# A change to a kernel

A Trainium2 kernel in raw Bass. Each change is traced through the code before it is run; then its result is given, and at the end why.

## The inputs

From the reference program:

~~~python
D_MODEL = 2048
BATCH = 1
SEQ = 256
DEPTH = 1
DEC_BATCH = 8
DEC_SEQ = 8
PAST_LEN = 2048
PAGE_SIZE = 128
N_HEADS = 16
HEAD_DIM = 64
N_KV = 4
GROUP = N_HEADS // N_KV
CMP_LEN = 32
CMP_STRIDE = 16
SEL_BLOCK = 64
SEL_TOP = 16
WINDOW = 512
Q_CHUNK = 64
WIN_QBLK = 128
SSM_WIDTH = D_MODEL // 2
SSM_GROUP = 16
SSM_NGROUPS = SSM_WIDTH // SSM_GROUP
SSM_STATE = 64
D_FF = ((-(-8 * D_MODEL // 3)) + 255) // 256 * 256
Q_COLS = N_HEADS * HEAD_DIM
KV_COLS = N_KV * HEAD_DIM
IN_COLS = Q_COLS + 6 * KV_COLS + 3 * N_HEADS + SSM_WIDTH + 2 * D_MODEL
EPS = 1e-6
NEG = -1e30
FORCE_SCORE = 1e4
kernel_name = 'nsa_s5_gated_hybrid_step'
~~~

The reference program's inputs, by name, type and shape:

~~~text
x_prompt: float32 [1, 256, 2048]
x_sample: float32 [8, 8, 2048]
cache_kv: float32 [1, 160, 128, 4, 4, 64]
state_win: float32 [1, 8, 512, 2, 4, 64]
state_ssm_re: float32 [1, 8, 64, 64]
state_ssm_im: float32 [1, 8, 64, 64]
page_table: int32 [8, 16]
g_mix: float32 [1, 2048]
w_in: float32 [1, 2048, 7728]
w_cmp_pe: float32 [1, 2, 32, 64]
w_cmp_pool: float32 [1, 2, 32]
w_cmp_phi: float32 [1, 2, 64, 64]
w_attn_out: float32 [1, 1024, 2048]
ssm_lam_re: float32 [1, 64, 64]
ssm_lam_im: float32 [1, 64, 64]
ssm_log_dt: float32 [1, 64]
ssm_b_re: float32 [1, 64, 64, 16]
ssm_b_im: float32 [1, 64, 64, 16]
ssm_c_re: float32 [1, 64, 16, 64]
ssm_c_im: float32 [1, 64, 16, 64]
ssm_d: float32 [1, 1024]
w_glu: float32 [1, 1024, 4096]
w_out: float32 [1, 2048, 2048]
g_ffn: float32 [1, 2048]
w_gate: float32 [1, 2048, 5632]
w_up: float32 [1, 2048, 5632]
w_down: float32 [1, 5632, 2048]
g_final: float32 [2048]
~~~

## The kernel

This version passes the check below. Parts that the changes do not touch are left out, as marked.

~~~python
from contextlib import ExitStack, contextmanager
import numpy as np
import concourse.bass as bass
from concourse import mybir
F32 = mybir.dt.float32
F32R = mybir.dt.float32r
I32 = mybir.dt.int32
ALU = mybir.AluOpType
ACT = mybir.ActivationFunctionType
AX_X = mybir.AxisListType.X
P = 128
DM = 2048
SEQ = 256
NB, NQ = 8, 8
NT = SEQ + NB * NQ
KT = DM // P
# ... lines 17 to 19 left out
WIN = 512
NG, NS, CH = 64, 64, 16
# ... lines 22 to 27 left out
GH = NG // 2
# ... lines 29 to 35 left out
C_Q, C_KV, C_GT, C_U, C_MG = 0, 1024, 2560, 2608, 3632
# ... lines 37 to 90 left out
_, CAT = small_constants()
CW = max(b for _, b in CAT.values())
def build(nc, ins, outs):
# ... lines 94 to 98 left out
    with ExitStack() as ctx:
        def sb(name, shape, dt=F32):
            return ctx.enter_context(nc.sbuf_tensor(name, shape, dt))
        sems, blocks, used = {}, [0], []
        lasting = ("raw_landed", "hi_ready", "split_ready", "tile_full", "bank_free", "stored", "y_stored", "x_spilled", "half_early", "sg_out", "early_")
        def S(name):
            if name not in sems:
                sems[name] = nc.alloc_semaphore(name if name.startswith(lasting) else f"{name}_{blocks[0]}")
            return sems[name]
# ... lines 108 to 114 left out
        PS = [ctx.enter_context(nc.psum_tensor(f"bank{i}", [P, 512], F32)) for i in range(8)]
        ctx.enter_context(nc.allow_non_contiguous_dma(reason="small parameter tables"))
# ... lines 117 to 129 left out
        rstd = sb("rstd", [P, NT])
# ... lines 131 to 146 left out
        def C(name, rows=P):
# ... lines 148 to 159 left out
        ident = C("ident")
# ... lines 161 to 172 left out
        def load_tile(eng, job, i, s, slot_queue=None):
            eng.wait_ge(S(f"split_ready{s}"), i + (job.base + 1))
# ... lines 175 to 183 left out
        def round_tile(act, job, i, s):
            act.wait_ge(S(f"raw_landed{s}"), i * (16 * job.dmas) + (job.landed + 16 * job.dmas))
            act.wait_ge(S(f"tile_full{s}"), i + (job.base + 1))
            nc.scalar.copy(w_hi[s][:, 0:job.kt * job.width], raw[s][:, 0:job.kt * job.width]).then_inc(S(f"hi_ready{s}"), 1)
        def rest_tile(dve, job, i, s):
            dve.wait_ge(S(f"hi_ready{s}"), i + (job.base + 1))
            nc.vector.tensor_tensor(w_lo[s][:, 0:job.kt * job.width], raw[s][:, 0:job.kt * job.width],
                                    w_hi[s][:, 0:job.kt * job.width].bitcast(F32),
                                    ALU.subtract).then_inc(S(f"split_ready{s}"), 1)
        def multiply(pe, job, i, s, hi, lo, k0=0, each=None, last=None, own=None, sides=None):
            sides = sides or range(job.wide)
            if 0 in sides:
                pe.wait_ge(S(f"split_ready{s}"), i + (job.base + 2))
            if 0 in sides and not (job.joined and s) and own is None:
                pe.wait_ge(S(f"bank_free{s}"), i + (job.base + 1))
# ... lines 199 to 214 left out
        def products(pe, job, hi, lo, k0=0, begun=0):
# ... lines 216 to 218 left out
        def full(eng, job, i, s):
            eng.wait_ge(S(f"tile_full{s}"), i + (job.base + 2))
        def follow(eng, jobs, split, reads, ahead=False):
# ... lines 222 to 255 left out
        job_q = [Job(2, KT, q_job_columns(gp), dmas=2) for gp in range(2)]
        job_u = Job(4, KT, plain(w_in, C_U))
        job_gt = Job(1, 8, halves, joined=True)
        job_kv = Job(6, KT, plain(w_in, C_KV))
# ... lines 260 to 266 left out
        with ExitStack() as alias:
            early = alias.enter_context(nc.sbuf_tensor("early", [P, 2 * KT * NT], F32))
        actr = kept.enter_context(nc.sbuf_tensor("actr", [P, 2, KT, NT], F32R))
        kvT = kept.enter_context(nc.sbuf_tensor("kvT", [P, 12, NT], F32))
        qT = kept.enter_context(nc.sbuf_tensor("qT", [P, 8, NT], F32))
        uT = oT
        UTa_flat = ysT[:, :, :].rearrange("p k n -> p (k n)")
        with ExitStack() as alias:
            alias.enter_context(nc.sbuf_tensor("w1_place", [P, 6 * KT * P], F32))
            raw3 = [alias.enter_context(nc.sbuf_tensor(f"half_raw{r}", [P, 8 * P], F32)) for r in range(3)]
            state_par = alias.enter_context(nc.sbuf_tensor("state_par", [P, 2560], F32))
        with ExitStack() as alias:
# ... lines 279 to 284 stand in the diff
        xrow = take(3 * DM).rearrange("p (t n) -> p t n", t=3)
        gT = take(NT)
        grow = take(P)
        junk = take(1024)
        diag = take(3 * P).rearrange("p (t n) -> p t n", t=3)
        rstdq = take(NT)
# ... lines 291 to 293 left out
        TOK = [P, P, NT - 2 * P]
# ... lines 295 to 297 left out
        class Gates:
            def __init__(self, t0, tiles, early=""):
                self.t0, self.n, self.early = t0, 2 * tiles, early
            def landing(self, n):
                return f"half_early{self.early}{n}" if n < 3 else f"w_landed{n % 3}"
        def half_load(eng, gates, n):
            if n >= 3:
                eng.wait_ge(S("w_split"), n - 2)
            col = C_MG + (gates.t0 + n // 2) * P
            eng.dma_start(raw3[n % 3][:, :].rearrange("p (k c) -> p k c", k=8),
                          w_in[(n % 2) * 1024:(n % 2 + 1) * 1024, col:col + P].rearrange("(k p) c -> p k c", p=P))\
                .then_inc(S(gates.landing(n)), 16)
# ... lines 310 to 314 left out
        lamn = par[:, 512:896].rearrange("p (a n) -> p a n", a=3)
        ldn = par[:, 896:898]
        Bn = par[:, 1024:2048].rearrange("p (r g c) -> p r g c", r=2, g=GH)
        tp = par[:, 2048:2560].rearrange("p (t g) -> p t g", t=16)
        gates = Gates(0, MG_S5, early="_s")
        with program() as block:
# ... lines 321 to 351 left out
            def _(pool):
# ... lines 353 to 367 left out
                for s in range(2):
                    pool.wait_ge(S(f"bank_free{s}"), job_u.base + job_u.n + 1)
# ... lines 370 to 376 left out
            def _(pe):
# ... lines 378 to 380 left out
                nc.tensor.transpose(PS[3][:, 0:48], grow[0:48, :], ident[0:48, 0:48]).then_inc(S("gcol_full"), 1)
                for s in range(2):
                    pe.sem_inc(S(f"tile_full{s}"), 1)
                def turn_x(k):
# ... lines 385 to 387 left out
                    for t in range(3):
                        tr = nc.tensor.transpose(PS[4 + k % 4][:, t * P:(t + 1) * P], xrow[:, t, k * P:(k + 1) * P], ident)
                    tr.then_inc(S("xt_full"), 1)
# ... lines 391 to 394 left out
                pe.wait_ge(S("split_ready0"), job_q[0].base + 2)
                pe.wait_ge(S("bank_free0"), job_q[0].base + 1)
# ... lines 397 to 412 left out
                multiply(pe, job_q[0], 1, 1, actr[:, 0], actr[:, 1], own=3)
                for job in (job_q[1], job_u, job_gt, job_kv):
# ... lines 415 to 417 left out
                for t in range(2):
                    tr = nc.tensor.transpose(PS[4][:, t * 48:(t + 1) * 48], gT[0:48, t * P:(t + 1) * P], ident[0:48, 0:48])
                tr.then_inc(S("gn_full"), 1)
                for br in range(3):
                    sel = C("gatesel", 48)[:, br * P:(br + 1) * P]
                    mm = pe.matmul(PS[5][:, br * 64:(br + 1) * 64], sel, gT[0:48, SEQ:NT], start=True, stop=True)
                mm.then_inc(S("gs_full"), 1)
                pe.wait_ge(S("pool_landed"), 176)
# ... lines 426 to 431 stand in the diff
                act.dma_start(grow[0:KT, :], g_mix[0].rearrange("(k p) -> k p", p=P)).then_inc(S("grow_landed"), 16)
                for b in range(2):
                    act.sem_inc(S(f"bank_free{b}"), 1)
# ... lines 435 to 437 left out
                def turn(ks):
                    for k in ks:
                        act.wait_ge(S("xt_full"), k + 1)
                        if k % 2:
                            nc.scalar.copy(xT[:, k, :], PS[4 + k % 4][:, 0:NT]).then_inc(S("xt_copied"), 1)
# ... lines 443 to 459 left out
                round_tile(act, job_q[0], 1, 1)
                round_tile(act, job_q[1], 0, 0)
# ... lines 462 to 465 left out
                jobs = (job_q[1], job_u, job_gt, job_kv)
                follow(act, jobs, round_tile, (None, None, gate_sigmoid, None), ahead=True)
                act.wait_ge(S("x_spilled"), 16)
                for a, lam in enumerate((lam_re, lam_im)):
                    act.dma_start(lamn[0:GH, a, :], lam[0].rearrange("(g h) p -> g (h p)", h=2)).then_inc(S("lam_landed"), 16)
                act.dma_start(ldn[0:GH, :], log_dt[0].rearrange("(g h) -> g h", h=2)).then_inc(S("lam_landed"), 16)
                for r, b in enumerate((b_re, b_im)):
# ... lines 473 to 478 stand in the diff
            def _(dve):
                V = nc.vector
                for s in range(2):
                    dve.sem_inc(S(f"split_ready{s}"), 1)
# ... lines 483 to 486 left out
                def turn(ks):
                    for k in ks:
# ... lines 489 to 491 left out
                        V.scalar_tensor_tensor(out=actr[:, 1, k, :], in0=PS[4 + k % 4][:, 0:NT], scalar=gcol[:, k:k + 1],
                                               in1=actr[:, 0, k, :].bitcast(F32), op0=ALU.mult, op1=ALU.subtract).then_inc(S("h_ready"), 1)
# ... lines 494 to 511 left out
                V.tensor_scalar(rstdq, PS[7][:, 0:NT], SC, None, ALU.mult).then_inc(S("norm_order"), 1)
                dve.wait_ge(S("norm_order"), 3)
                def scale_in(job, dst, t0, by, own=False):
                    def read(i, s):
                        full(dve, job, i, s)
                        V.tensor_tensor(dst[:, bass.ds(i * 2 + (t0 + s), 1), :].rearrange("p a n -> p (a n)"), PS[2 * i + s if own else s][:, 0:NT],
                                        by, ALU.mult).then_inc(S(f"bank_free{s}"), 1)
                    return read
                def u_in(i, s):
                    full(dve, job_u, i, s)
                    V.tensor_tensor(uT[:, bass.ds(i * 2 + s, 1), :].rearrange("p o n -> p (o n)").rearrange("p (s a) -> p a s", s=L),
                                    PS[s][:, 0:NT].rearrange("p (a s) -> p a s", s=L), rstd[:, :].rearrange("p (a s) -> p a s", s=L),
                                    ALU.mult).then_inc(S(f"bank_free{s}"), 1)
                def gate_scale(i, s):
                    if s:
                        full(dve, job_gt, i, s)
                        V.tensor_tensor(gT[0:48, :], PS[0][0:48, 0:NT], rstd[0:48, :], ALU.mult).then_inc(S("bank_free0"), 1)
                        dve.wait_ge(S("bank_free0"), job_gt.base + 2)
                        dve.sem_inc(S("gates_scaled"), 1)
                        dve.sem_inc(S("bank_free1"), 1)
                first = scale_in(job_q[0], qT, 0, rstdq, own=True)
                first(0, 0)
                first(0, 1)
                first(1, 0)
                rest_tile(dve, job_q[1], 0, 0)
# ... lines 537 to 542 stand in the diff
                for br in range(3):
                    V.tensor_tensor(sq[:, 0, br * 64:(br + 1) * 64].rearrange("p (b q) -> p b q", q=NQ),
                                    PS[5][:, br * 64:(br + 1) * 64].rearrange("p (b q) -> p b q", q=NQ),
                                    C("qmask").unsqueeze(1).broadcast_to([P, NB, NQ]), ALU.mult).then_inc(S("gs_masked"), 1)
                dve.wait_ge(S("gs_masked"), 3)
                V.tensor_reduce(gS[:, :, :], sq[:, 0, 0:192].rearrange("p (r b q) -> p r b q", r=3, q=NQ), AX_X, ALU.add)\
                    .then_inc(S("gs_ready"), 1)
                dve.wait_ge(S("pool_landed"), 176)
                dve.wait_ge(S("consts_landed"), 16)
                V.tensor_tensor(poolw[:, :, :, :], pcol.unsqueeze(3).broadcast_to([P, 2, 2, 8]),
# ... lines 553 to 562 stand in the diff
        def half_round(act, gates, n):
            act.wait_ge(S(gates.landing(n)), 16 * max(n // 3, 1))
            if n >= 2:
                act.wait_ge(S("w_used"), n - 1)
            nc.scalar.copy(half_hi[n % 2][:, :], raw3[n % 3][:, :]).then_inc(S("w_rounded"), 1)
        def half_rest(dve, n):
            dve.wait_ge(S("w_rounded"), n + 1)
            nc.vector.tensor_tensor(half_lo[n % 2][:, :], raw3[n % 3][:, :], half_hi[n % 2][:, :].bitcast(F32), ALU.subtract).then_inc(S("w_split"), 1)
        def gate_out(dve, gates, t):
# ... lines 572 to 574 left out
            nc.vector.tensor_tensor(sgb[t % 2], PS[t % 2][:, 0:NT], rstd[:, :], ALU.mult).then_inc(S("gate_read"), 1)
# ... lines 576 to 578 left out
        def dense_pe(pe, gates):
            at = [0]
            def D():
                n = at[0]
                if n == gates.n:
                    return
                at[0] += 1
                pe.wait_ge(S("w_split"), n + 1)
                t, h = n // 2, n % 2
                if h == 0 and t == 1 and gates.t0:
                    pe.wait_ge(S("last_gate_read"), 1)
                if h == 0 and t >= 2:
                    pe.wait_ge(S("gate_read"), t - 1)
                for k in range(8):
                    for m, (w, x) in enumerate(((half_hi, 0), (half_hi, 1), (half_lo, 0))):
                        mm = pe.matmul(PS[t % 2][:, 0:NT], w[h][:, k * P:(k + 1) * P], actr[:, x, 8 * h + k, :],
# ... lines 595 to 603 stand in the diff
                    return
# ... lines 605 to 611 stand in the diff
            return D
# ... lines 613 to 621 stand in the diff
                    return
# ... lines 623 to 629 stand in the diff
        inner = phase.enter_context(ExitStack())
        inner.enter_context(nc.sbuf_tensor("state_par_place", [P, 2560], F32))
        open_arena(inner, "arena2")
        PG = 4
        NPART = GH // PG
        NPAR = GH
# ... lines 636 to 642 left out
        H0 = take_m(2 * NB * GH).rearrange("p (r b g) -> p r b g", r=2, b=NB)
        FinP = take_m(2 * GH).rearrange("p (r g) -> p r g", r=2)
        sc = take_m(3 * 2 * GH).rearrange("p (t r g) -> p t r g", t=3, r=2)
# ... lines 646 to 649 left out
        PK = take(2 * 9 * GH).rearrange("p (r k g) -> p r k g", r=2, k=9)
        NPI = take(9 * GH).rearrange("p (k g) -> p k g", k=9)
        NPR = take(9 * GH).rearrange("p (k g) -> p k g", k=9)
# ... lines 653 to 661 left out
        EB = [take_ys(256).rearrange("p (r s c) -> p r s c", r=2, s=L) for _ in range(4)]
# ... lines 663 to 666 left out
        t1 = t1_flat.rearrange("p (g k c) -> p g k c", g=PG, k=9)
# ... lines 668 to 675 left out
        with program() as block:
            @block.sync
            def _(sp):
                def spread_g(part):
                    sp.wait_ge(S("g_diag"), part + 1)
                    if part >= 2:
                        sp.wait_ge(S("y_full"), 2 * (part - 1))
# ... lines 683 to 688 left out
                for part in range(NPART):
# ... lines 690 to 696 left out
                    if part == FIN_AT:
                        for r, (op, os) in enumerate(((sre_prompt, sre_sample), (sim_prompt, sim_sample))):
# ... lines 699 to 702 left out
                            sp.dma_start(op[0, 0].rearrange("(g h) p -> g (h p)", h=2), stg_fin[0:GH, r, 2, :]).then_inc(S("stored"), 16)
                sp.wait_ge(S("x_spilled"), 16)
            @block.gpsimd
            def _(pool):
                G = nc.gpsimd
                G.memset(Ha[:, 0, :, :], 0.0).then_inc(S("h_zero"), 1)
                pool.wait_ge(S("eb_ready"), GH)
                for b in range(2):
                    nc.gpsimd.memset(Tt[b], 0.0).then_inc(S("t_zero"), 1)
                for part in range(NPART):
                    if part:
                        pool.wait_ge(S("g_diag"), part)
                    for h in range(2):
                        nc.gpsimd.tensor_tensor(dI[0:CH, h], C("chandiag", CH).unsqueeze(1).broadcast_to([CH, PG, CH]),
                                                dcol[0:CH, h, part * PG:(part + 1) * PG].unsqueeze(2).broadcast_to([CH, PG, CH]),
                                                ALU.mult).then_inc(S("d_ready"), 1)
                    pool.wait_ge(S("d_ready"), 2 * part + 2)
                    pool.wait_ge(S("g_copied"), 2 * (part + 1))
# ... lines 721 to 730 stand in the diff
                                                 Cn[:, r, t, :, :].rearrange("p d s -> p (d s)"), ident)
                tr.then_inc(S("ct_full"), 1)
                for r in range(2):
# ... lines 734 to 741 stand in the diff
                    bank = PS[4 + m % 2]
                    pe.wait_ge(S("eb_ready"), m + 1)
                    if m >= 2:
                        pe.wait_ge(S("e_staged"), m - 1)
                    for r in range(2):
                        tr = nc.tensor.transpose(bank[:, r * P:(r + 1) * P], EB[m % 4][:, r].rearrange("p s c -> p (s c)"), ident)
                    tr.then_inc(S("turned"), 1)
# ... lines 749 to 766 left out
                def taps(part):
                    pe.wait_ge(S("q_ready"), part + 1)
                    for u in range(2):
# ... lines 770 to 772 left out
                        for r in range(2):
                            for side in range(2):
                                i = 2 * side + u
                                for h in range(2):
                                    rows, at = slice(h * 64, (h + 1) * 64), 64 * side + 32 * h
# ... lines 778 to 780 left out
                def outputs_of(part):
                    pe.wait_ge(S(f"t_landed{part % 2}"), 128 * (part // 2 + 1))
                    for u in range(2):
# ... lines 784 to 792 left out
                        for r in range(2):
                            for side in range(2):
                                i = 2 * side + u
                                for h in range(2):
                                    rows = slice(h * 64, (h + 1) * 64)
                                    mm = pe.matmul(out[h][side], Ha[rows, :, r, part * PG + i],
                                                   Q[part % 3][rows, r, i, 1:L + 1, :].rearrange("p k c -> p (k c)"), start=False, stop=r == 1)
                        mm.then_inc(S("y_full"), 1)
                def turn_final():
                    pe.wait_ge(S("fin_ready"), 1)
                    pe.wait_ge(S("g_copied"), 2 * NPART)
                    for r in range(2):
                        for t in range(2):
                            nc.tensor.transpose(PS[2 + r][:, t * P:(t + 1) * P], FinS[:, r, 4 * t:4 * t + 4, :].rearrange("p b g -> p (b g)"), ident)
                        nc.tensor.transpose(PS[2 + r][0:GH, 256:384], FinP[:, r, :], ident).then_inc(S("fin_full"), 1)
                pe.wait_ge(S("e_copied"), GH)
# ... lines 809 to 813 left out
                for part in range(NPART):
# ... lines 815 to 817 left out
                    if part + 2 < NPART:
                        taps(part + 2)
                    D()
                    if part == FIN_AT:
# ... lines 822 to 828 stand in the diff
                act.wait_ge(S("arg_ready"), 1)
                nc.scalar.activation(tp[:, 6, :], tp[:, 4, :], ACT.Exp).then_inc(S("mag_ready"), 1)
                act.wait_ge(S("arg_ready"), 2)
                nc.scalar.activation(tp[:, 9, :], tp[:, 7, :], ACT.Sin)
                nc.scalar.activation(tp[:, 10, :], tp[:, 8, :], ACT.Sin).then_inc(S("sin_ready"), 1)
                act.wait_ge(S("ct_full"), 1)
                for r in range(2):
                    for b in range(2):
                        for h in range(2):
                            nc.scalar.copy(Ct[h * 64:(h + 1) * 64, r, b * 16:(b + 1) * 16, :],
                                           PS[4 + 2 * r + b][h * 64:(h + 1) * 64, :].rearrange("p (g h c) -> p g h c", h=2, c=CH)[:, :, h, :])
                act.wait_ge(S("h0_full"), 1)
                nc.scalar.copy(H0.rearrange("p r b g -> p (r b g)"), PS[3][:, :]).then_inc(S("ct_ready"), 1)
# ... lines 842 to 847 left out
                for m in range(GH):
# ... lines 849 to 851 left out
                    nc.scalar.copy(stg[m % 2], PS[4 + m % 2][:, 0:256]).then_inc(S("e_staged"), 1)
# ... lines 853 to 872 left out
                for part in range(NPART):
                    if part >= 2:
                        act.wait_ge(S(f"y_stored{part % 2}"), 32 * (part // 2))
                    for u in range(2):
                        act.wait_ge(S("y_full"), 2 * part + u + 1)
# ... lines 878 to 886 left out
                for n in range(3):
                    act.wait_ge(S("w_split"), gates.n - 2 + n)
                    half_load(act, gates_p, n)
            @block.vector
            def _(dve):
                V = nc.vector
                order = [0]
                def link(ins):
# ... lines 895 to 905 stand in the diff
                V.tensor_tensor(tp[:, 4, :], tp[:, 0, :], tp[:, 3, :], ALU.mult).then_inc(S("arg_ready"), 1)
                link(V.tensor_tensor(tp[:, 5, :], tp[:, 1, :], tp[:, 3, :], ALU.mult))
                link(V.tensor_scalar(tp[:, 7, :], tp[:, 5, :], float(1 / (2 * np.pi)), MAGIC, ALU.mult, ALU.add))
                link(V.tensor_scalar(tp[:, 7, :], tp[:, 7, :], MAGIC, None, ALU.subtract))
# ... lines 910 to 917 left out
                V.tensor_tensor(PK[:, 0, 1, :], tp[:, 6, :], tp[:, 10, :], ALU.mult)
                link(V.tensor_tensor(PK[:, 1, 1, :], tp[:, 6, :], tp[:, 9, :], ALU.mult))
                V.memset(PK[:, 0, 0, :], 1.0)
# ... lines 921 to 931 left out
                link(V.tensor_tensor(tp[:, 12, :], tp[:, 12, :], tp[:, 13, :], ALU.subtract))
                V.tensor_tensor(tp[:, 14, :], tp[:, 10, :], tp[:, 9, :], ALU.mult)
                link(V.tensor_tensor(tp[:, 15, :], tp[:, 12, :], tp[:, 9, :], ALU.mult))
                for k in (1, 2, 4):
                    a, ks = [pw4[:, t, 0:k, :] for t in range(4)], slice(1, k + 1)
                    top_r, top_i = (PK[:, r, k, :].unsqueeze(1).broadcast_to([P, k, GH]) for r in range(2))
                    V.tensor_tensor(a[0], PK[:, 0, ks, :], top_r, ALU.mult)
                    V.tensor_tensor(a[1], PK[:, 1, ks, :], top_i, ALU.mult)
                    V.tensor_tensor(a[2], PK[:, 0, ks, :], top_i, ALU.mult)
                    link(V.tensor_tensor(a[3], PK[:, 1, ks, :], top_r, ALU.mult))
                    V.tensor_tensor(PK[:, 0, k + 1:2 * k + 1, :], a[0], a[1], ALU.subtract)
                    link(V.tensor_tensor(PK[:, 1, k + 1:2 * k + 1, :], a[2], a[3], ALU.add))
                    if k == 2:
# ... lines 945 to 950 stand in the diff
                def make_b(gs):
                    n = gs.stop - gs.start
                    fr, fi = (tp[:, 14 + r, gs].unsqueeze(2).broadcast_to([P, n, CH]) for r in range(2))
                    V.tensor_tensor(Bb[:, 0, gs], Bn[:, 0, gs], fr, ALU.mult)
                    V.tensor_tensor(Bb[:, 1, gs], Bn[:, 1, gs], fr, ALU.mult)
                    V.tensor_tensor(tb[:, 0, gs], Bn[:, 1, gs], fi, ALU.mult)
                    link(V.tensor_tensor(tb[:, 1, gs], Bn[:, 0, gs], fi, ALU.mult))
                    V.tensor_tensor(Bb[:, 0, gs], Bb[:, 0, gs], tb[:, 0, gs], ALU.subtract)
                    link(V.tensor_tensor(Bb[:, 1, gs], Bb[:, 1, gs], tb[:, 1, gs], ALU.add))
                make_b(slice(0, 8))
                D()
                dve.wait_ge(S("ct_ready"), 1)
                def spread_pair(m):
                    v = m % 2
                    bb = Bb[:, :, m, :].unsqueeze(2).broadcast_to([P, 2, L, CH])
                    rk = [RK[:, r, m, :].unsqueeze(1).unsqueeze(3).broadcast_to([P, 2, L, CH]) for r in range(2)]
# ... lines 967 to 969 left out
                        dve.wait_ge(S("eb_ready"), m - 1)
                    V.tensor_tensor(tA[v], bb, rk[0], ALU.mult)
                    V.tensor_tensor(tB[v], bb, rk[1], ALU.mult).then_inc(S("eb_parts"), 1)
# ... lines 973 to 1004 stand in the diff
                dve.wait_ge(S("h_zero"), 1)
                a8r = PK[:, 0, L, :].unsqueeze(1).broadcast_to([P, 2, GH])
                link(V.tensor_copy(Ha[:, NPC:NCH, :, :].rearrange("p b r g -> p r b g"), H0))
                def state_step(state, extra, out):
                    V.tensor_tensor(sc[:, 0], a8r, state, ALU.mult)
                    V.tensor_tensor(sc[:, 1, 0, :], NPI[:, L, :], state[:, 1, :], ALU.mult)
                    link(V.tensor_tensor(sc[:, 1, 1, :], PK[:, 1, L, :], state[:, 0, :], ALU.mult))
# ... lines 1012 to 1017 left out
                dve.sem_inc(S("h_done"), 1)
                D()
                make_q(2)
                def final_states():
                    dve.wait_ge(S("q_ready"), NPART)
# ... lines 1023 to 1031 left out
                    dve.sem_inc(S("fin_ready"), 1)
                def keep_final():
                    for r in range(2):
                        dve.wait_ge(S("fin_full"), r + 1)
                        V.tensor_copy(stg_fin[:, r, 0:2, :], PS[2 + r][:, 0:256].rearrange("p (t n) -> p t n", t=2))
                        V.tensor_copy(stg_fin[0:GH, r, 2, :], PS[2 + r][0:GH, 256:384]).then_inc(S("fin_copied"), 1)
# ... lines 1038 to 1072 left out
        gates = gates_p
# ... lines 1074 to 1098 left out
        with program() as block:
# ... lines 1100 to 1130 left out
            def _(pool):
                nc.gpsimd.memset(Gp, 0.0).then_inc(S("pads_zero"), 1)
                nc.gpsimd.memset(Vbd, 0.0).then_inc(S("pads_zero"), 1)
                nc.gpsimd.tensor_copy(ks[:, 0:2, :], kvT[:, 4:6, SEQ:NT]).then_inc(S("qs_ready"), 1)
                nc.gpsimd.tensor_copy(ks[:, 2:4, :], kvT[:, 8:10, SEQ:NT]).then_inc(S("qs_ready"), 1)
# ... lines 1136 to 1143 left out
                for b in range(NB):
                    for g in range(2):
                        nc.gpsimd.tensor_tensor(qst[b][:, g, :].rearrange("p (h n q) -> p h n q", h=2, n=4),
                                                qT[:, 4 * g:4 * g + 4, SEQ + b * NQ:SEQ + (b + 1) * NQ].unsqueeze(1).broadcast_to([P, 2, 4, NQ]),
                                                C("half").unsqueeze(2).unsqueeze(3).broadcast_to([P, 2, 4, NQ]), ALU.mult).then_inc(S("queries_staged"), 1)
# ... lines 1149 to 1151 left out
                nc.gpsimd.tensor_copy(u_q, qT[:, :, 0:P]).then_inc(S("unit_staged"), 1)
                for br in range(2):
                    nc.gpsimd.tensor_copy(u_k[br], kvT[:, 4 + 4 * br:6 + 4 * br, 0:P]).then_inc(S("unit_staged"), 1)
                pool.wait_ge(S("unit_staged"), 3)
            @block.scalar
            def _(act):
                act.wait_ge(S("last_gate_read"), 1)
                act.dma_start(sg_dram[:, MG_S5 - 1, :], sgb[1]).then_inc(S("sg_out1"), 16)
                for n, (t, c) in enumerate(kv_turns):
                    if n % 2:
                        act.wait_ge(S("turn_full"), n + 1)
                        nc.scalar.copy(kvp[0:TOK[t], t, c * 512:(c + 1) * 512], PS[4 + n % 4][0:TOK[t], :]).then_inc(S("turned_act"), 1)
# ... lines 1164 to 1172 left out
                for qt in range(2):
# ... lines 1174 to 1179 left out
                    nc.scalar.copy(PcT, PS[7][:, :]).then_inc(S("pct_copied"), 1)
# ... lines 1181 to 1204 left out
            def _(pe):
                for n, (t, c) in enumerate(kv_turns):
                    if n >= 4:
                        pe.wait_ge(S(("turned_dve", "turned_act")[n % 2]), n // 2 - 1)
                    for j in range(4):
                        tr = nc.tensor.transpose(PS[4 + n % 4][0:TOK[t], j * P:(j + 1) * P], kvT[:, 4 * c + j, t * P:t * P + TOK[t]], ident)
                    tr.then_inc(S("turn_full"), 1)
# ... lines 1212 to 1229 left out
                for qt in range(2):
# ... lines 1231 to 1240 left out
                    for g in range(4):
                        tr = nc.tensor.transpose(PS[7][:, g * P:(g + 1) * P], Pc[:, 4 * g:4 * g + 4, :].rearrange("p h c -> p (h c)"), ident)
                    tr.then_inc(S("pct_full"), 1)
# ... lines 1244 to 1253 left out
                for n in range(NW + 2):
# ... lines 1255 to 1267 left out
                    if 1 <= n <= NW:
# ... lines 1269 to 1273 left out
                        for kb in range(qt + 1):
                            for h in range(4):
                                tr = nc.tensor.transpose(PS[4 + kb][:, h * P:(h + 1) * P], Sb[m % 2][:, h, kb * P:(kb + 1) * P], ident)
                        tr.then_inc(S("pt_full"), 1)
# ... lines 1278 to 1290 left out
                for c in range(2):
                    for j in range(4):
                        tr = nc.tensor.transpose(PS[2 + c][:, j * P:(j + 1) * P],
                                                 oacc[1][:, 2 * (4 * c + j):2 * (4 * c + j) + 2, :].rearrange("p h d -> p (h d)"), ident)
                    tr.then_inc(S("ot_full"), 1)
            @block.vector
            def _(dve):
                V = nc.vector
                dve.wait_ge(S("sg_out1"), 16 * ((MG_S5 - 1) // 2))
                V.tensor_tensor(sgb[1], PS[1][:, 0:NT], rstd[:, :], ALU.mult).then_inc(S("last_gate_read"), 1)
                order = [0]
                def link(ins):
                    order[0] += 1
                    ins.then_inc(S("p_order"), 1)
                    dve.wait_ge(S("p_order"), order[0])
# ... lines 1306 to 1322 left out
                V.tensor_copy(Gr, Gp[:, 2:4, :].unsqueeze(2).broadcast_to([P, 2, 4, 32])).then_inc(S("pgr_ready"), 1)
# ... lines 1324 to 1329 left out
                for qt in range(2):
# ... lines 1331 to 1340 left out
                    V.tensor_tensor(Sc, Sc, cm.unsqueeze(2).broadcast_to([P, NH, NC_P]), ALU.subtract).then_inc(S("pc_shifted"), 1)
# ... lines 1342 to 1446 left out
        actr = phase.enter_context(nc.sbuf_tensor("act2", [P, 2, KT, NT], F32R))
# ... lines 1448 to 1460 left out
        hi, lo = actr[:, 0], actr[:, 1]
# ... lines 1462 to 1503 left out
        with program() as block:
            @block.sync
            def _(sp):
# ... lines 1507 to 1555 left out
                for t in (0, 2):
                    dst, rows = outputs[t]
                    sp.wait_ge(S("rows_dve"), 1 + t // 2)
                    sp.dma_start(dst, yrow[t][0:rows, :]).then_inc(S("yrow_stored"), 16)
# ... lines 1560 to 1601 left out
            def _(pe):
# ... lines 1603 to 1612 left out
                def turn_and_pool(b, q):
                    for pair in range(2):
                        bank = turn_bank("keys", b, 2 * q + pair)
                        for j in range(2):
                            n = (b * NQUAD + q) * QP + 2 * pair + j
                            page_wait(pe, n)
                            for g in range(2):
                                tr = nc.tensor.transpose(bank[:, (2 * j + g) * P:(2 * j + g + 1) * P],
                                                         held(n // QP)[:, n % QP, 512 + g * P:512 + (g + 1) * P], ident)
                        tr.then_inc(S("turned"), 1)
# ... lines 1623 to 1635 left out
                def turn_pooled(b):
                    bank = turn_bank("pooled", b, 0)
                    pe.wait_ge(S("pooled_kept"), b + 1)
                    for a in range(4):
                        tr = nc.tensor.transpose(bank[:, a * P:(a + 1) * P], pq[:, a * P:(a + 1) * P], ident)
                    tr.then_inc(S("turned"), 1)
# ... lines 1642 to 1649 left out
                def turn_unit(n):
                    bank = turn_bank("u", n, 0)
                    pe.wait_ge(S("u_exp"), n + 1)
                    for h in range(4):
                        tr = nc.tensor.transpose(bank[:, h * P:(h + 1) * P], u_s[n % 2][:, h, :], ident)
                    tr.then_inc(S("turned"), 1)
# ... lines 1656 to 1664 left out
                def turn_prompt(c):
                    bank = turn_bank("o", 0, c)
                    pe.wait_ge(S("u_done"), NU)
                    for j in range(4):
                        tr = nc.tensor.transpose(bank[:, j * P:(j + 1) * P],
                                                 oacc0[:, 2 * (4 * c + j):2 * (4 * c + j) + 2, :].rearrange("p h d -> p (h d)"), ident)
                    tr.then_inc(S("turned"), 1)
# ... lines 1672 to 1687 left out
                def turn_p(k, n):
                    bank = turn_bank("p", k, n)
                    pe.wait_ge(S("p_ready"), 2 * k + (1 if n < 4 else 2))
                    if n < 5:
                        for j in range(4):
                            src = Ss[k % 3][:, (4 * n + j) * P:(4 * n + j + 1) * P] if n < 4 else Sws[k % 2][:, j * P:(j + 1) * P]
                            tr = nc.tensor.transpose(bank[:, j * P:(j + 1) * P], src, ident)
                    else:
                        nc.tensor.transpose(bank[0:NQ, 0:P], Ss[k % 3][:, PAST:PAST + NQ], ident)
                        tr = nc.tensor.transpose(bank[0:NQ, P:2 * P], Sws[k % 2][:, WIN:WIN + NQ], ident)
                    tr.then_inc(S("turned"), 1)
# ... lines 1699 to 1721 left out
                def turn_od(k):
                    pe.wait_ge(S("od_ready"), k + 1)
                    nc.tensor.transpose(PS[5][:, P:2 * P], ods[k % 2].rearrange("p u d -> p (u d)"), ident).then_inc(S("odT_full"), 1)
# ... lines 1725 to 1738 left out
                def turn_recent(m):
# ... lines 1740 to 1743 left out
                    for pair in range(2):
                        bank = turn_bank("window", m, pair)
                        for j in range(2):
                            for g in range(2):
                                tr = nc.tensor.transpose(bank[:, (2 * j + g) * P:(2 * j + g + 1) * P],
# ... lines 1749 to 1775 left out
                def turn_y(n):
# ... lines 1777 to 1780 left out
                    for j in range(4):
                        tr = nc.tensor.transpose(bank[:, j * P:j * P + TOK[t]], yn[0:TOK[t], t, (4 * c + j) * P:(4 * c + j + 1) * P],
# ... lines 1783 to 1922 left out
                def turn_rows(n):
# ... lines 1924 to 1926 left out
                    for t in range(3):
                        for j in range(4):
                            tr = nc.tensor.transpose(PS[4 + t][0:TOK[t], j * P:(j + 1) * P], xr[:, 4 * n + j, t * P:t * P + TOK[t]], ident)
# ... lines 1930 to 2208 left out
                def link(ins):
                    order[0] += 1
                    ins.then_inc(S("s_order"), 1)
                    dve.wait_ge(S("s_order"), order[0])
# ... lines 2213 to 2508 left out
~~~

## The check

Each version is built for the chip and then run in the instruction-level simulator with its race detector on. The run must end, and the outputs must be finite and agree with the reference within bounds. A version can fail by a data race, a semaphore race, a deadlock, NaN or inf, wrong values, a read of memory that it has not written, or a refusal by the build. The simulator fills memory that was never written with NaN and refuses most reads of bytes that still belong to an earlier tile.

## Change 1, to the kernel above

~~~diff
--- before.py
+++ after.py
@@ -279,6 +279,9 @@
             alias.enter_context(nc.sbuf_tensor("unit_place", [P, 3840], F32))
             unit_in = alias.enter_context(nc.sbuf_tensor("unit_in", [P, 2056], F32))
         phase = ExitStack()
+        with ExitStack() as alias:
+            half_hi, half_lo = ([alias.enter_context(nc.sbuf_tensor(f"half_{kind}{s}", [P, 8 * P], F32R)) for s in range(2)]
+                                for kind in ("hi", "lo"))
         open_weights(phase, "w1")
         open_arena(phase, "arena1")
         take = scratch()
@@ -426,6 +429,10 @@
                 for v in range(2):
                     mm = pe.matmul(PS[6][:, v:v + 1], pe32[0:32, v].rearrange("p d s -> p (d s)"), pl32[0:32, v:v + 1], start=True, stop=True)
                 mm.then_inc(S("pec_full"), 1)
+                pe.wait_ge(S("ldt_rows"), 1)
+                for a in range(3):
+                    tr = nc.tensor.transpose(PS[2][:, a * GH:(a + 1) * GH], lamn[0:GH, a, :], ident[0:GH, 0:GH])
+                tr.then_inc(S("lam_full"), 1)
             @block.scalar
             def _(act):
                 act.dma_start(cst[:, 0:P], consts[:, 0:P]).then_inc(S("ident_landed"), 16)
@@ -473,6 +480,10 @@
                     for h in range(2):
                         act.dma_start(Bn[h * 64:(h + 1) * 64, r, :, :], b[0].rearrange("(g h) p c -> h p g c", h=2)[h])\
                             .then_inc(S("bn_landed"), 16)
+                act.wait_ge(S("split_ready0"), job_kv.base + job_kv.n + 1)
+                for n in range(2):
+                    act.wait_ge(S(gates.landing(n)), 16)
+                    nc.scalar.copy(half_hi[n][:, :], raw3[n][:, :]).then_inc(S("first_rounded"), 1)
                 act.wait_ge(S("lam_landed"), 48)
                 act.wait_ge(S("bn_landed"), 64)
             @block.vector
@@ -537,6 +548,9 @@
                 first(1, 1)
                 follow(dve, (job_q[1], job_u, job_gt, job_kv), rest_tile,
                        (scale_in(job_q[1], qT, 4, rstdq), u_in, gate_scale, scale_in(job_kv, kvT, 0, rstd[:, :])), ahead=True)
+                dve.wait_ge(S("lam_landed"), 48)
+                V.tensor_copy(lamn[0:GH, 2, :].rearrange("p (h s) -> p h s", h=2),
+                              ldn[0:GH, :].unsqueeze(2).broadcast_to([GH, 2, 64])).then_inc(S("ldt_rows"), 1)
                 dve.wait_ge(S("gn_full"), 1)
                 V.tensor_copy(gN[:, :, :], PS[4][:, 0:96].rearrange("p (t c) -> p t c", t=2)).then_inc(S("gn_ready"), 1)
                 dve.wait_ge(S("gs_full"), 1)
@@ -553,10 +567,10 @@
                                 C("submask").unsqueeze(1).unsqueeze(1).broadcast_to([P, 2, 2, 8]), ALU.mult).then_inc(S("poolw_ready"), 1)
                 dve.wait_ge(S("pec_full"), 1)
                 V.tensor_copy(pec[:, :], PS[6][:, 0:2]).then_inc(S("pec_ready"), 1)
+                dve.wait_ge(S("lam_full"), 1)
         phase.close()
         halves_w = phase.enter_context(ExitStack())
-        half_hi, half_lo = ([halves_w.enter_context(nc.sbuf_tensor(f"half_{kind}{s}", [P, 8 * P], F32R)) for s in range(2)]
-                            for kind in ("hi", "lo"))
+        halves_w.enter_context(nc.sbuf_tensor("halves_place", [P, 4 * 8 * P], F32R))
         mid = halves_w.enter_context(nc.sbuf_tensor("mid", [P, 8192], F32))
         halves_w.enter_context(nc.sbuf_tensor("half_raw_place", [P, 3 * 8 * P], F32))
         sgb = [sq[:, s, :] for s in range(2)]
@@ -595,9 +609,12 @@
                                        start=h == 0 and k == 0 and m == 0, stop=h == 1 and k == 7 and m == 2)
                 mm.then_inc(S("w_used"), 1)
             return D
-        def dense_act(act, gates):
+        def dense_act(act, gates, done=0):
             at = [0]
-            half_round(act, gates, 0)
+            if done:
+                act.sem_inc(S("w_rounded"), done)
+            else:
+                half_round(act, gates, 0)
             def D():
                 n = at[0]
                 if n == gates.n:
@@ -605,7 +622,7 @@
                 at[0] += 1
                 if 1 <= n < gates.n - 2:
                     half_load(act, gates, n + 2)
-                if n + 1 < gates.n:
+                if done <= n + 1 < gates.n:
                     half_round(act, gates, n + 1)
                 if n % 2 == 0 and n >= 2:
                     gate_store(act, gates, n // 2 - 1)
@@ -613,9 +630,12 @@
         def end_act(act, gates):
             tiles = gates.n // 2
             gate_store(act, gates, tiles - 1)
-        def dense_dve(dve, gates):
+        def dense_dve(dve, gates, done=0):
             at = [0]
-            half_rest(dve, 0)
+            if done:
+                dve.sem_inc(S("w_split"), done)
+            else:
+                half_rest(dve, 0)
             def D():
                 n = at[0]
                 if n == gates.n:
@@ -623,7 +643,7 @@
                 at[0] += 1
                 if n % 2 == 0 and n >= 2:
                     gate_out(dve, gates, n // 2 - 1)
-                if n + 1 < gates.n:
+                if done <= n + 1 < gates.n:
                     half_rest(dve, n + 1)
             return D
         gates_p = Gates(MG_S5, MG_ALL - MG_S5, early="_p")
@@ -721,10 +741,8 @@
                     nc.gpsimd.tensor_tensor(Ga[part % 2][0:CH, :, :, 0:CH], Ga[part % 2][0:CH, :, :, 0:CH], dI[0:CH], ALU.add).then_inc(S("g_diag"), 1)
             @block.tensor
             def _(pe):
-                pe.wait_ge(S("ldt_rows"), 1)
-                for a in range(3):
-                    tr = nc.tensor.transpose(PS[2][:, a * GH:(a + 1) * GH], lamn[0:GH, a, :], ident[0:GH, 0:GH])
-                tr.then_inc(S("lam_full"), 1)
+                D = dense_pe(pe, gates)
+                D()
                 for r in range(2):
                     for t in range(8):
                         tr = nc.tensor.transpose(PS[4 + 2 * r + t // 4][:, (t % 4) * P:(t % 4 + 1) * P],
@@ -734,8 +752,7 @@
                     for t in range(2):
                         tr = nc.tensor.transpose(PS[3][:, (2 * r + t) * P:(2 * r + t + 1) * P], h0n[:, r, t, :], ident)
                 tr.then_inc(S("h0_full"), 1)
-                D = dense_pe(pe, gates)
-                for _ in range(6):
+                for _ in range(5):
                     D()
                 pe.wait_ge(S("ct_ready"), 1)
                 def turn_pair(m):
@@ -822,7 +839,7 @@
                         turn_final()
             @block.scalar
             def _(act):
-                D = dense_act(act, gates)
+                D = dense_act(act, gates, done=2)
                 D()
                 act.wait_ge(S("lam_ready"), 1)
                 nc.scalar.activation(tp[:, 3, :], tp[:, 2, :], ACT.Exp).then_inc(S("dt_ready"), 1)
@@ -895,11 +912,8 @@
                     order[0] += 1
                     ins.then_inc(S("s5_order"), 1)
                     dve.wait_ge(S("s5_order"), order[0])
-                V.tensor_copy(lamn[0:GH, 2, :].rearrange("p (h s) -> p h s", h=2),
-                              ldn[0:GH, :].unsqueeze(2).broadcast_to([GH, 2, 64])).then_inc(S("ldt_rows"), 1)
-                D = dense_dve(dve, gates)
+                D = dense_dve(dve, gates, done=2)
                 D()
-                dve.wait_ge(S("lam_full"), 1)
                 V.tensor_copy(tp[:, 0:3, :], PS[2][:, 0:96].rearrange("p (a g) -> p a g", a=3)).then_inc(S("lam_ready"), 1)
                 dve.wait_ge(S("lam_ready"), 1)
                 dve.wait_ge(S("dt_ready"), 1)
@@ -945,6 +959,7 @@
                         D()
                 V.tensor_scalar(NPI, PK[:, 1], -1.0, None, ALU.mult)
                 link(V.tensor_scalar(NPR, PK[:, 0], -1.0, None, ALU.mult))
+                D()
                 for s in range(L):
                     ins = V.tensor_copy(RK[:, :, :, s], PK[:, :, L - 1 - s, :])
                 link(ins)
@@ -973,32 +988,36 @@
                     dve.wait_ge(S("eb_parts"), m + 1)
                     V.tensor_tensor(EB[m % 4][:, 0], tA[v][:, 0], tB[v][:, 1], ALU.subtract)
                     V.tensor_tensor(EB[m % 4][:, 1], tB[v][:, 0], tA[v][:, 1], ALU.add).then_inc(S("eb_ready"), 1)
-                def make_q(part):
+                def make_q(part, rows_of=(0, 1)):
                     gs = slice(part * PG, (part + 1) * PG)
                     def spread(table):
                         return table[:, :, gs].rearrange("p k g -> p g k").unsqueeze(3).broadcast_to([P, PG, 9, CH])
                     def rows(r):
                         return Ct[:, r, gs, :].unsqueeze(2).broadcast_to([P, PG, 9, CH])
                     q = Q[part % 3]
-                    if part:
-                        dve.wait_ge(S("q_ready"), part)
-                    if part >= 3:
-                        dve.wait_ge(S("y_full"), 2 * (part - 2))
-                    V.tensor_tensor(q[:, 0], rows(0), spread(PK[:, 0]), ALU.mult)
-                    link(V.tensor_tensor(t1, rows(1), spread(NPI), ALU.mult))
-                    link(V.tensor_tensor(q[:, 0], q[:, 0], t1, ALU.add))
-                    V.tensor_tensor(q[:, 1], rows(0), spread(NPI), ALU.mult)
-                    link(V.tensor_tensor(t1, rows(1), spread(NPR), ALU.mult))
-                    V.tensor_tensor(q[:, 1], q[:, 1], t1, ALU.add).then_inc(S("q_ready"), 1)
+                    if 0 in rows_of:
+                        if part:
+                            dve.wait_ge(S("q_ready"), part)
+                        if part >= 3:
+                            dve.wait_ge(S("y_full"), 2 * (part - 2))
+                        V.tensor_tensor(q[:, 0], rows(0), spread(PK[:, 0]), ALU.mult)
+                        link(V.tensor_tensor(t1, rows(1), spread(NPI), ALU.mult))
+                        link(V.tensor_tensor(q[:, 0], q[:, 0], t1, ALU.add))
+                    if 1 in rows_of:
+                        V.tensor_tensor(q[:, 1], rows(0), spread(NPI), ALU.mult)
+                        link(V.tensor_tensor(t1, rows(1), spread(NPR), ALU.mult))
+                        V.tensor_tensor(q[:, 1], q[:, 1], t1, ALU.add).then_inc(S("q_ready"), 1)
                 for m in range(3):
                     spread_pair(m)
-                    D()
-                make_b(slice(8, GH))
+                    if m:
+                        D()
                 for m in range(GH):
                     if m + 3 < GH:
                         spread_pair(m + 3)
-                    if m in (12, 20):
-                        make_q(m // 8 - 1)
+                    if m in (1, 3, 5):
+                        make_b(slice(4 * m + 4, 4 * m + 12))
+                    if m in (10, 14, 18, 22):
+                        make_q((m - 10) // 8, rows_of=((m - 10) // 4 % 2,))
                     if m % 2:
                         D()
                 dve.wait_ge(S("e_copied"), GH)
~~~

### Trace

1. Hunks in order.
 - Setup: `half_hi`, `half_lo` (4 tensors of [P, 1024] F32R, 16 KiB per partition) are now allocated inside an `alias` stack just before `open_weights(phase, "w1")`.
 - First program, PE: three transposes of `lamn` into PS[2][:, 0:96], `ldt_rows` wait, `lam_full` increment.
 - First program, Scalar: wait on `split_ready0`, then two copies `raw3[n]` -> `half_hi[n]`, `first_rounded` incremented.
 - First program, Vector: `ldn` broadcast into `lamn[0:GH, 2]`, `ldt_rows`; a closing wait on `lam_full`.
 - Second-phase memory: `halves_place` [P, 4096] F32R instead of the four tensors.
 - `dense_act`, `dense_dve`: a parameter `done` replaces work by `sem_inc`.
 - Second program: PE starts with D(), then 5 more; Scalar and Vector pass `done=2`; the `lamn` work is removed.
 - Vector: a D() is moved, `make_b` and `make_q` are split.

2. Placement. The four half tensors take 4 × 1024 × 4 = 16384 B. `halves_place` takes 4096 × 4 = 16384 B, first in `halves_w` after `phase.close()`. The alias starts where `phase` starts, so the addresses agree. `mid` adds 32768 B, giving 49152 B, which equals `w1_place` (6 × 16 × 128 × 4). `half_raw_place` then lies where `raw3` lies. Nothing grows in the second phase. During the first program the half tensors overlay the first 16 KiB of the w1 weights.

3. Does the Scalar copy into `half_hi[0]` and `half_hi[1]` overwrite live weights? They cover the first 8192 B, exactly one w1 tile of 2048 F32. `rest_tile` increments `split_ready0` after reading `raw[0]`, and with one initial `sem_inc` the last kv tile (i = n-1) gives base + n + 1. The Scalar wait is on precisely that value. If the first w1 tensor is `raw[0]`, every use has ended, since Scalar's own `round_tile` read precedes that split. The body of `open_weights` is left out, so this placement cannot be proved; the chosen wait fits it. The copies read `raw3[n]` after `gates.landing(n)` reaches 16, the same value `half_round` used for n = 0 and 1.

4. `lamn` in the first program. Vector waits `lam_landed` 48 (two lam DMAs and one for `ldn`, 3 × 16), writes row block 2, and increments `ldt_rows`. PE waits for it and transposes [32, 128] blocks into PS[2]. The full count is a proper DMA completion. PS[2] was an own bank of `job_q[0]`, i = 1, s = 0. It is read by `first(1, 0)`, which precedes the `ldt_rows` copy on Vector. That read's completion also feeds `bank_free0`, which later kv tiles wait for. Is there a cycle? Vector waits `gn_full`, `gs_full` and `pec_full`, all produced before PE waits `ldt_rows` or independently of it; `ldt_rows` itself is issued before those waits. Vector's last wait, `lam_full`, is raised by PE behind its wait on `ldt_rows`, which Vector has issued by then. It closes.

5. Semaphores with `done=2`. Scalar does `act.sem_inc(S("w_rounded"), 2)` and skips `half_round` for 0 and 1: D at n = 0 tests `2 <= 1`, false. At n = 1, `2 <= 2` runs `half_round(2)`, which waits `w_used` 1, supplied by PE's first D. Its increment takes `w_rounded` to 3. Vector does `sem_inc(S("w_split"), 2)`; D at n = 0 skips `half_rest(1)`, and n = 1 runs `half_rest(2)`, waiting `w_rounded` 3. Counts agree. PE's first D waits `w_split` 1, its second waits 2, and its third waits 3.

6. Who writes the operands PE reads at n = 0 and 1? `dense_pe` runs `(half_hi, 0), (half_hi, 1), (half_lo, 0)` on `w[h]`. `half_hi[0]` and `[1]` come from the new Scalar copies, ordered by the end of the first program. `half_lo[0]` and `half_lo[1]` were formerly written by `half_rest(dve, 0)` and `half_rest(dve, 1)`; both calls are now skipped. Is there a replacement in the first program? The Vector hunks there add only the wait on `lam_landed`, the `lamn` copy and the wait on `lam_full`. Scalar increments `first_rounded` twice, yet no added line waits on it, and no added line writes `half_lo`. Could an omitted line do so? Omitted lines are unchanged, and in the old code the half tensors did not exist at that point and `first_rounded` did not either. So no subtraction fills `half_lo` for tiles 0 and 1.

7. What lies there then? Bytes 8192 to 16383 of the w1 region were written under the w1 tensors' names (the second weight tile) and never under `half_lo`. PE's first D in the second program waits only `w_split` 1, met by the bare `sem_inc`, then reads `half_lo[0]` at its third matmul of k = 0. `half_rest(dve, 2)` writes `half_lo[0]`, but it follows `w_rounded` 3, which needs `w_used` 1, the increment of that same D's last matmul. So the read comes first on every schedule. `half_lo[1]` is read at n = 1 before `half_rest(3)` likewise. These bytes still belong to the earlier weight tile. If they were accepted, full-size weights would be added as a remainder and the gate tile 0 would be wrong.

8. Remaining hunks. `make_b` slices at m = 1, 3, 5: 8:16, 16:24, 24:32. `spread_pair(m + 3)` reaches index 8 at m = 5, after the m = 1 slice; index 16 at m = 13 and 24 at m = 21 are also late enough. `make_q` at m = 10, 14, 18, 22 gives (part, row) = (0,0), (0,1), (1,0), (1,1); each `t1` reuse follows a `link`ed add or, after row 1 of part 0, the `q_ready` wait of part 1. `q_ready` still rises once per part.

9. D counts. Vector adds one D after `NPR` and drops the one at m = 0, so the total is unchanged. `gate_out` at an even n needs n halves used. PE has 6 Ds before `ct_ready`, as before (1 + 5), and its first D needs nothing from the later Vector work. PE's PS[0] use in that D follows the program boundary, while PS[2] waits intact for the `tp` copy. The neighbouring Ds left out prevent a full tally, but no cycle shows in the printed lines.

10. Weighing. The missing fill of `half_lo[0]` and `[1]` is certain on every schedule and is met at the first dense D of the second program, before any output. Nothing is unordered about it, because a program boundary separates the old writes. Forecast: the read is refused as bytes of an earlier tensor. Wrong values is the second possibility if the aliasing goes unnoticed.

Verdict before the run: it reads memory that it has not written, or goes out of bounds (chance of passing: 3 in 100).

### Result

The version read memory that it had not written, or went out of bounds.

~~~text
RuntimeError: Attempt to read data for sbuf tensor half_lo0 (id: 37) accessed memory that's potentially conflicting with
  - w1_hi0 (line 141, 
~~~

## Trying a fix

Steps 6 and 7 found it. The refused tensor half_lo0 is half_lo[0]; the printed earlier owner is w1_hi0, after which the message is cut. half_lo[1] has the same gap. Vector must write both after first_rounded reaches 2, when follow has already waited for the last tile_full.

~~~diff
--- before.py
+++ after.py
@@ -569,4 +569,8 @@
                 V.tensor_copy(pec[:, :], PS[6][:, 0:2]).then_inc(S("pec_ready"), 1)
                 dve.wait_ge(S("lam_full"), 1)
+                dve.wait_ge(S("first_rounded"), 2)
+                for n in range(2):
+                    V.tensor_tensor(half_lo[n][:, :], raw3[n][:, :], half_hi[n][:, :].bitcast(F32), ALU.subtract).then_inc(S("first_split"), 1)
+                dve.wait_ge(S("first_split"), 2)
         phase.close()
         halves_w = phase.enter_context(ExitStack())
~~~

Both remainders are written before the program boundary, so the bare increments of w_split become true. The last full waits cover PE's reads of w1_hi0, and Scalar's copies do not depend on Vector's closing lines, so no cycle is added. No tensor grows. The remaining risk is a hidden fault in the moved D() or the split make_b and make_q, whose neighbouring lines are partly left out. Chance of passing: 84 in 100.

The patched version failed with a data race.

~~~text
RaceCondition: Single-core race (core 0)
READ(xT) without proper synchronization with prior op WRITE(xT) which is Activation instruction #107, but this READ is only synchronized with Activation instructions through #104.
Prior Instruction I-3567 : ACT TensorCopy wait:S[e_full_1]>=1 out=[dt.float32@xT_set:[[5120, 128], [32, 2], [64, 40]]] in=[dt.float32@bank6_set:[[512, 128], [1, 80]]]  update:S[e_copied_1]++1
Current Instruction I-4265 : DVE TensorTensor out=[dt.float32@arena2_set+256:[[4712, 128], [1, 128]]] in=[dt.float32@xT_set+1280:[[5120, 128], [1, 128]], dt.float32@xT_set+2512:[[5120, 128], [1, 8], [0, 16]]] op=AluOpType.mult 
~~~

### A second try, on top of the first

The first fault is gone; another that it hid now shows. In the READ's operands, 1280 is 1024 + 16 × 16, Bn[:, 0, 16:24], and 2512 is 2048 + 14 × 32 + 16, tp[:, 14, 16:24]. So I-4265 is make_b at m = 3. I-3567 writes 2 × 40 words at steps 32 and 64 from offset 0 of xT, so the copy overwrites parts of Bn. Step 8 checked only that each slice precedes its spread_pair. Change 1 moved these reads behind Vector increments that let the copies start. Every make_b must end before spread_pair(3), where the passing version had it. One slice in each pass of the range(3) loop supplies that and keeps the split.

~~~diff
--- before.py
+++ after.py
@@ -1014,4 +1014,5 @@
                 for m in range(3):
                     spread_pair(m)
+                    make_b(slice(8 * m + 8, 8 * m + 16))
                     if m:
                         D()
@@ -1019,6 +1020,4 @@
                     if m + 3 < GH:
                         spread_pair(m + 3)
-                    if m in (1, 3, 5):
-                        make_b(slice(4 * m + 4, 4 * m + 12))
                     if m in (10, 14, 18, 22):
                         make_q((m - 10) // 8, rows_of=((m - 10) // 4 % 2,))
~~~

The slices 8:16, 16:24 and 24:32 now all precede the fourth eb_ready, as the single make_b did in the passing version, so whatever ordered the copies behind those reads should hold again. The number of D() calls is unchanged and link counts itself. What remains is the earlier make_q at m = 10, whose buffers are set in left-out lines, and the moved D(). Chance of passing: 80 in 100.

The patched version passed the check.

The run confirms both fills and the earlier `make_b` slices; the patched version was not run on a chip. It cures both faults, but gives up the slices at m = 1, 3, 5 inside the GH loop. "Every make_b must end before spread_pair(3)" is too strong: their reads must be ordered before the first copy over the bytes that they read. The message gives that copy's place in `xT` and the line is left out, so the printed lines do not show its destination by name. The chain from Vector's increments to that copy, and the last `tile_full` wait, are guesses at left-out lines.

## Why change 1 failed

The refusal follows the check's statement that most reads of bytes still belonging to an earlier tile are refused. Before the change, `half_rest` wrote each remainder and its completion raised `w_split`, so the count stood for data. A bare `sem_inc` carries no data.

The second fault is a write over a source that is still to be read. The Trainium skill's page "Trainium Architecture — The Big Picture" states that engines run in parallel and are ordered through semaphores. Before the change, `make_b(slice(8, GH))` ended before the GH loop, and no later increment of Vector could come before its reads. The increments from inside that loop did not cover reads placed after them.

A chip would be harmed: by the code, the matmul would add stale old bytes, likely rounded kv weights, in place of remainders, spoiling gate tile 0 (not run).

The trace in hindsight. The forecast was right about the refusal. Step 6 decided it by asking who writes each operand of `dense_pe` once both `half_rest` calls are skipped; step 7 showed that `half_rest(2)` cannot come before PE's first D. Step 3 rested on the left-out body of `open_weights`, and the message does not print the raw buffer that it supposes.

Step 8 fell short: "late enough" held for the use of each `Bb` slice, but it never asked when the source `Bn` is overwritten. The first refusal hid that race. Step 9's `gate_out` count and D tally rested on left-out lines; the patched version passed with the moved D() in place. The first message settles the choice in step 10: the read is refused before any values are compared.

To carry over. When a change moves the first trips of a split into an earlier program and replaces them with `sem_inc`, list every buffer that the skipped calls wrote, here both `half_hi` and `half_lo`, and find the new write of each before its first read. When it moves a read later, as with `make_b`, also find the next write over the bytes read and what orders it after that read.
